# Adaptive-norm block with mLSTM and differential-attention branches and output projection

A Trainium2 kernel in Tile, and a series of changes to it. Each change is traced through the code, then its result is given.

`build` records operations into a `Program`, and `nc.issue(tc.nc)` then issues them to the five engines. The two large SBUF tiles `ar` and `af` are carved by offset into h groups, weights, attention buffers and scratch that share bytes at different times. Four groups of 512 tokens are loaded, normalised and transposed into hi and lo h parts by `load_x` and `make_h`. `phase_a` projects queries, keys, values and gates to DRAM for each half of the sequence, `attention` reads them back, and `phase_m`, `mlstm` and `out_proj` follow from the h parts that `spill_h` saved. Recorded reads and writes of shared bytes set the order, while `nc.hold` additionally places operations behind an earlier one.

## The inputs

The reference program's inputs, by name, type and shape:

~~~text
x: float32 [1, 2048, 1024]
c: float32 [1, 1024]
norm_w: float32 [1, 1024]
w_ada: float32 [1, 1024, 3072]
b_ada: float32 [1, 3072]
w_in: float32 [1, 1024, 9224]
b_i: float32 [1, 4]
b_f: float32 [1, 4]
conv_q_w: float32 [1, 4, 1024]
conv_k_w: float32 [1, 4, 1024]
m_norm_w: float32 [1, 1024]
lambda_q1: float32 [1, 64]
lambda_k1: float32 [1, 64]
lambda_q2: float32 [1, 64]
lambda_k2: float32 [1, 64]
a_norm_w: float32 [1, 128]
rel_bias: float32 [32, 8]
w_out: float32 [1, 2048, 1024]
final_norm_w: float32 [1024]
~~~

## The kernel

This version passes the check below. Parts that the changes do not touch are left out, as marked.

~~~python
import heapq
import numpy as np
import concourse.bass as bass
import concourse.tile as tile
from concourse import mybir
F32 = mybir.dt.float32
F32R = mybir.dt.float32r
AF = mybir.ActivationFunctionType
ALU = mybir.AluOpType
AX = mybir.AxisListType
PSUM = bass.MemoryType.PSUM
DRAM = bass.MemoryType.DRAM
P = 128
S = 2048
D = 1024
NT = S // P
KT = D // P
MH = 4
MD = 256
AH = 8
EPS = 1e-6
BIG = 1e30
C_MQ, C_MK, C_MV, C_MO, C_MZ, C_MI = 0, 1024, 2048, 3072, 4096, 5120
C_AQ = 5128
C_AK, C_AV, C_AZ = C_AQ + 1024, C_AQ + 2048, C_AQ + 3072
def bucket_table():
# ... lines 27 to 32 left out
    for xx in range(383):
        nn = 255 - xx
        if nn >= 0:
            t[b[nn], xx] = 1.0
        else:
            t[32, xx] = 1.0
    t[32, 383] = 1.0
    return t
NR = 36864
NF = 14888
HT = (0, 8192, 16384, 0)
KV = 8192
ATT = 24576
W0 = 28672
MST = 8192
SML = 10272
RAW = 11296
TMP = 13344
def shaped(a, shape):
    if len(shape) == 2:
        return a.rearrange("p (a b) -> p a b", a=shape[0])
    if len(shape) == 3:
        return a.rearrange("p (a b c) -> p a b c", a=shape[0], b=shape[1])
    return a
class Lane:
    def __init__(self, prog, name):
        self.prog, self.name = prog, name
    def __getattr__(self, method):
        def note(*args, **kwargs):
            self.prog.note(self.name, method, args, kwargs)
        return note
class Program:
    LANES = ("tensor", "vector", "scalar", "gpsimd", "sync")
    CELL = {"SB": 32, "PSUM": 512, "DRAM": 512}
    SELF = {"tensor": 0.0, "vector": 130.0, "scalar": 150.0, "gpsimd": 130.0, "sync": 0.0}
    CROSS = {"tensor": 420.0, "vector": 180.0, "scalar": 200.0, "gpsimd": 180.0, "sync": 100.0}
    def __init__(self):
        self.ops = []
        self.wrote, self.read = {}, {}
        self.hold = None
        for n in self.LANES:
            setattr(self, n, Lane(self, n))
# ... lines 75 to 102 left out
    def width(ap):
        n = 1
        for d in ap.shape[1:]:
            n *= d
        return n
# ... lines 108 to 205 left out
    def issue(self, nc):
        for k in self.order():
            lane, method, args, kwargs = self.ops[k][:4]
            getattr(getattr(nc, lane), method)(*args, **kwargs)
class K:
    def __init__(self, tc, ins, out):
        self.tc = tc
        self.nc = Program()
        self.i = ins
        self.out = out
    def r(self, off, shape):
        return shaped(self.ar[:, off:off + int(np.prod(shape))], shape)
    def f(self, off, shape, dt=F32, parts=P):
        a = self.af[0:parts, off:off + int(np.prod(shape))]
        return shaped(a if dt is F32 else a.bitcast(dt), shape)
    def split(self, hi, lo, src, scale=1.0, lo_eng=None):
        nc = self.nc
        nc.scalar.activation(hi, src, AF.Copy, scale=scale)
        hf = hi.bitcast(F32)
        if scale == 1.0:
            (lo_eng or nc.vector).tensor_tensor(lo, src, hf, op=ALU.subtract)
        else:
            nc.vector.scalar_tensor_tensor(lo, src, scale, hf, op0=ALU.mult, op1=ALU.subtract)
    def build(self):
        tc, nc = self.tc, self.nc
        with tc.tile_pool(name="cst", bufs=1) as cst, \
             tc.tile_pool(name="ps", bufs=1, space=PSUM) as ps, \
             tc.tile_pool(name="dr", bufs=1, space=DRAM) as dr, \
# ... lines 234 to 236 left out
            self.ar = cst.tile([P, NR], F32R, name="ar")
            self.af = cst.tile([P, NF], F32, name="af")
            self.banks()
            self.constants()
            self.columns()
            self.load_x(0)
            for g in range(4):
                self.adaln(g)
                at = len(nc.ops) - 1
                self.make_h(0, (2 * g, 2 * g + 1))
            nc.hold = at
            self.load_x(1)
            self.make_h(1)
            nc.hold = None
            self.hs = HT[0:2]
            mid = iter((lambda: (self.late_constants(), self.bias_tiles(), self.spill_h(0, 0)),
                        lambda: (self.out_gate(), self.gate_rows(0), self.spill_h(0, 1)),
                        lambda: (self.load_x(2), self.make_h(2), self.load_x(3), self.spill_h(1, 0)),
                        lambda: self.spill_h(1, 1)))
            self.phase_a(0, mid)
            self.make_h(3)
            self.hs = HT[2:4]
            self.attention(0)
            self.phase_a(1)
            for q in range(4):
                self.spill_h(2 + q // 2, q % 2)
            self.gate_rows(1)
            self.gates()
            self.attention(1)
            self.phase_m(0)
            self.phase_m(1)
            self.mlstm()
            self.out_proj()
            nc.issue(tc.nc)
    def scratch(self):
        dr = self.dr
        def d(name, shape):
            return dr.tile(shape, F32, name=name)
# ... lines 275 to 282 left out
        self.dG = [d(f"dG{t}", [P, 8, 512]) for t in range(4)]
        self.dH = [d(f"dH{t}", [2, P, KT, 512]) for t in range(4)]
        self.dC = [d(f"dC{t}", [P, 8, 512]) for t in range(4)]
        self.dB = d("dB", [P, D])
        self.dT = [d(f"dT{h}", [P * 513]) for h in range(AH)]
        self.dM = d("dM", [64, P])
    def banks(self):
        ps = self.ps
        self.ring = {
            "S": [ps.tile([P, 1024], F32, name=f"ps_S{j}") for j in range(2)],
            "tr": [ps.tile([P, 512], F32, name="ps_tr")],
            "pv": [ps.tile([P, 512], F32, name="ps_pv")],
            "pj": [ps.tile([P, 512], F32, name=f"ps_pj{j}") for j in range(2)],
        }
        self.ring["mm"] = [t[:, j * 512:(j + 1) * 512] for t in self.ring["S"] for j in range(2)]
        self.ring["hh"] = self.ring["mm"] + self.ring["tr"] + self.ring["pv"]
        self.turn = {t: 0 for t in self.ring}
    def psum(self, tag, name=None):
        r = self.ring[tag]
        self.turn[tag] += 1
        return r[self.turn[tag] % len(r)]
    def constants(self):
        nc, cst = self.nc, self.cst
        from concourse.masks import make_identity
        self.ident = cst.tile([P, P], F32, name="ident")
        make_identity(self.tc.nc, self.ident)
        self.ones = cst.tile([P, P], F32, name="ones")
        nc.gpsimd.memset(self.ones, 1.0)
        self.half = cst.tile([P, 8], F32, name="half")
        nc.gpsimd.memset(self.half, -0.5)
        self.tri = cst.tile([P, P], F32, name="tri")
        nc.gpsimd.affine_select(self.tri, self.ones, pattern=[[1, P]], compare_op=ALU.is_ge,
                                fill=0.0, base=0, channel_multiplier=-1)
        self.hst = cst.tile([P, 3, NT], F32, name="hst")
        self.halo = cst.tile([P, 16, 3], F32, name="halo")
        nc.gpsimd.memset(self.halo, 0.0)
    def late_constants(self):
        nc, cst = self.nc, self.cst
        cw = self.cols[:, 104:168]
        nc.vector.tensor_scalar(cw[:, 0:32], cw[:, 0:32], 1.0 / 64.0, None, op0=ALU.mult)
        self.cw = cw.rearrange("p (j k c) -> p j k c", j=2, k=4)
        self.mnw = self.cols[:, 96:104]
        nc.vector.tensor_scalar(self.mnw, self.mnw, 0.25, None, op0=ALU.mult)
        self.anw = self.cols[:, 168:169]
        nc.vector.tensor_scalar(self.anw, self.anw, 0.4, None, op0=ALU.mult)
        self.bif = cst.tile([P, 8], F32, name="bif")
        nc.sync.dma_start(out=self.bif[:, 0:4], in_=self.i["b_i"][0:1, :].to_broadcast([P, 4]))
        nc.sync.dma_start(out=self.bif[:, 4:8], in_=self.i["b_f"][0:1, :].to_broadcast([P, 4]))
        lq = self.f(MST, [4, 64])
        for j, nm in enumerate(("lambda_q1", "lambda_k1", "lambda_q2", "lambda_k2")):
            nc.sync.dma_start(out=lq[:, j, :], in_=self.i[nm][0:1, :].to_broadcast([P, 64]))
        lt = self.f(MST + 256, [2, 64])
        ls = cst.tile([P, 2], F32, name="ls")
        self.nlam = cst.tile([P, 1], F32, name="nlam")
        for j in range(2):
            nc.vector.tensor_tensor(lt[:, j, :], lq[:, 2 * j, :], lq[:, 2 * j + 1, :], op=ALU.mult)
        nc.vector.tensor_reduce(ls, lt, axis=AX.X, op=ALU.add)
        nc.scalar.activation(ls, ls, AF.Exp)
        nc.vector.tensor_tensor(self.nlam, ls[:, 1:2], ls[:, 0:1], op=ALU.subtract)
        nc.vector.tensor_scalar(self.nlam, self.nlam, -0.2, None, op0=ALU.add)
    def rsqrt(self, dst, src, scale, n, tmp):
        nc = self.nc
        nc.vector.tensor_scalar(tmp, src, scale, EPS, op0=ALU.mult, op1=ALU.add)
        nc.gpsimd.tensor_tensor(dst, tmp, self.half[:, :n], op=ALU.pow)
    def ht(self, slot, lo):
        return self.r(self.hs[slot] + lo * 4096, [KT, 512])
    def wring(self, lo):
        return self.r(W0 + lo * 3072, [KT, 3 * P])
    def columns(self):
        nc, cst = self.nc, self.cst
        self.cols = cst.tile([P, 169], F32, name="cols")
        i = self.i
        sets = (((0, i["c"][0]), (32, i["b_ada"][0, 0:2048]), (64, i["norm_w"][0]), (96, i["m_norm_w"][0])),
                ((0, i["conv_q_w"][0].rearrange("k c -> (k c)")), (32, i["conv_k_w"][0].rearrange("k c -> (k c)")),
                 (64, i["a_norm_w"][0])))
        for n, (vecs, parts) in enumerate(zip(sets, (104, 65))):
            rows = self.f(RAW + n * P, [P], parts=parts)
            if n == 0:
                nc.gpsimd.memset(rows, 0.0)
            for at, src in vecs:
                nc.sync.dma_start(out=rows[at:at + src.shape[0] // P, :], in_=src.rearrange("(k p) -> k p", p=P))
            pt = self.psum("pj")
            nc.tensor.transpose(pt[:, 0:parts], rows, self.ident[0:parts, 0:parts])
            nc.vector.tensor_copy(self.cols[:, 104 * n:104 * n + parts], pt[:, 0:parts])
        c8 = self.cols[:, 0:8]
        th = cst.tile([P, KT], F32, name="cth")
        nc.scalar.activation(th, c8, AF.Tanh, scale=0.5)
        self.sc = cst.tile([P, KT], F32, name="sc")
        nc.vector.scalar_tensor_tensor(self.sc, th, 1.0, c8, op0=ALU.add, op1=ALU.mult)
        nc.vector.tensor_scalar(self.sc, self.sc, 0.5, None, op0=ALU.mult)
        self.shift = cst.tile([P, KT], F32, name="shift")
        self.gsc = cst.tile([P, KT], F32, name="gsc")
    def adaln(self, g):
        nc = self.nc
        acc = self.f(SML + 512 * (g % 2), [2, 256])
        for s in range(2):
# ... lines 379 to 384 left out
            for j in range(4):
                k = 4 * s + j
                if k == 0:
                    nc.vector.tensor_scalar(acc, slab[:, j], self.sc[:, 0:1], None, op0=ALU.mult)
                else:
                    nc.vector.scalar_tensor_tensor(acc, slab[:, j], self.sc[:, k:k + 1], acc,
                                                   op0=ALU.mult, op1=ALU.add)
        pm = self.psum("pj")
        ks = slice(2 * g, 2 * g + 2)
        for q, dst in ((1, self.gsc), (0, self.shift)):
            for j in range(2):
                nc.tensor.matmul(pm[:, 2 * q + j:2 * q + j + 1], acc[:, q, j * P:(j + 1) * P], self.ones[:, 0:1],
                                 start=True, stop=True)
            nc.vector.tensor_tensor(dst[:, ks], pm[:, 2 * q:2 * q + 2],
                                    self.cols[:, 32 + 8 * q + 2 * g:34 + 8 * q + 2 * g], op=ALU.add)
        nc.vector.scalar_tensor_tensor(self.gsc[:, ks], self.gsc[:, ks], 1.0,
                                       self.cols[:, 64 + 2 * g:66 + 2 * g], op0=ALU.add, op1=ALU.mult)
    def load_x(self, tg):
        nc = self.nc
        x = self.i["x"][0]
        junk = self.f(TMP, [1024]) if tg else self.ring["S"][0]
        ss, tmp, rr = (self.hst[:, q, 4 * tg:4 * tg + 4] for q in range(3))
        for j in range(4):
            t = tg * 4 + j
            xt = self.f((0 if tg == 1 else 4096) + 1024 * j, [1024])
            nc.sync.dma_start(out=xt, in_=x[t * P:(t + 1) * P, :])
            nc.scalar.activation(junk, xt, AF.Square, accum_out=ss[:, j:j + 1])
            self.rsqrt(rr[:, j:j + 1], ss[:, j:j + 1], 1.0 / D, 1, tmp[:, j:j + 1])
            nc.vector.tensor_scalar(xt, xt, rr[:, j:j + 1], None, op0=ALU.mult)
    def make_h(self, tg, ks=range(KT)):
        nc = self.nc
        ybuf = [self.f((TMP if tg < 2 else 0) + 512 * j, [512]) for j in range(3)]
        xt = [self.f((0 if tg == 1 else 4096) + 1024 * j, [1024]) for j in range(4)]
        for k in ks:
            pt = self.psum("hh")
            for j in range(4):
                nc.tensor.transpose(pt[:, j * P:(j + 1) * P], xt[j][:, k * P:(k + 1) * P], self.ident)
            y = ybuf[k % 3]
            nc.scalar.activation(y, pt, AF.Identity, bias=self.shift[:, k:k + 1], scale=self.gsc[:, k:k + 1])
            hi, lo = (self.r(HT[tg] + 4096 * j, [KT, 512])[:, k, :] for j in range(2))
            if tg == 0 and k < 6:
                nc.scalar.activation(hi, y, AF.Copy)
            else:
                nc.vector.tensor_copy(hi, y)
            eng = nc.vector if k % 2 and (tg or k > 5) else nc.gpsimd
            eng.tensor_tensor(lo, y, hi.bitcast(F32), op=ALU.subtract)
    def spill_h(self, tg, lo):
        src = self.r(HT[tg] + 4096 * lo, [KT, 512]).bitcast(F32)
        for q in range(0, KT, 2):
            self.nc.sync.dma_start(out=self.dH[tg][lo][:, q:q + 2, :], in_=src[:, q:q + 2, :])
    def load_h(self, half):
        for tg in (2 * half, 2 * half + 1):
            for lo in range(2):
                self.nc.sync.dma_start(out=self.ht(tg % 2, lo).bitcast(F32), in_=self.dH[tg][lo])
    def out_gate(self):
        nc = self.nc
        ga, gb = self.f(4096, [1024]), self.f(5120, [1024])
        for k in range(KT):
            slab = self.f(6144 + 1024 * (k % 2), [1024])
            nc.sync.dma_start(out=slab, in_=self.i["w_ada"][0, k * P:(k + 1) * P, 2048:3072])
            if k == 0:
                nc.vector.tensor_scalar(ga, slab, self.sc[:, 0:1], None, op0=ALU.mult)
            else:
                nc.vector.scalar_tensor_tensor(ga, slab, self.sc[:, k:k + 1], ga, op0=ALU.mult, op1=ALU.add)
        nc.sync.dma_start(out=gb, in_=self.i["b_ada"][0:1, 2048:3072].to_broadcast([P, 1024]))
        for n in range(2):
            pg = self.psum("pv")
            cs = slice(n * 512, (n + 1) * 512)
            nc.tensor.matmul(pg, self.ones, ga[:, cs], start=True, stop=True)
            nc.vector.tensor_tensor(gb[:, cs], pg, gb[:, cs], op=ALU.add)
        nc.sync.dma_start(out=self.dB, in_=gb)
    def gate_rows(self, half):
        nc, cst = self.nc, self.cst
        G = self.r(34816, [KT, 16])
        if half == 0:
            gw = self.f(TMP + 1024, [KT, 8])
            nc.sync.dma_start(out=gw, in_=self.i["w_in"][0, :, C_MI:C_MI + 8].rearrange("(k p) c -> p k c", p=P))
            nc.vector.tensor_copy(G[:, :, 0:8], gw)
            nc.vector.tensor_tensor(G[:, :, 8:16], gw, G[:, :, 0:8].bitcast(F32), op=ALU.subtract)
            self.pre = cst.tile([P, NT, 8], F32, name="pre")
        gr = self.f(TMP, [1024], parts=16)
        for tg in range(2):
            pg = self.psum("tr")
            n = 0
            for k in range(KT):
                for lo in range(2):
                    nc.tensor.matmul(pg[0:16, :], G[:, k, :], self.ht(tg, lo)[:, k, :],
                                     start=(n == 0), stop=(n == 15))
                    n += 1
            nc.vector.tensor_copy(gr[:, tg * 512:(tg + 1) * 512], pg[0:16, :])
        pt = self.psum("tr")
        ptv = pt[:, 0:128].rearrange("p (c g) -> p c g", g=16)
        for c in range(8):
            nc.tensor.transpose(ptv[:, c, :], gr[:, c * P:(c + 1) * P], self.ident[0:16, 0:16])
        pre = self.pre[:, 8 * half:8 * half + 8, :]
        nc.vector.tensor_copy(pre, ptv[:, :, 8:16])
        nc.vector.tensor_tensor(pre, ptv[:, :, 0:8], pre, op=ALU.add)
    def gates(self):
        nc, cst = self.nc, self.cst
        ao = TMP
        def tmp_(n, parts=P):
            nonlocal ao
            a = self.f(ao, [n], parts=parts)
            ao += n
            return a
        pre = self.pre
        nc.vector.tensor_tensor(pre, pre, self.bif.unsqueeze(1).to_broadcast([P, NT, 8]), op=ALU.add)
        def t64(name):
            return cst.tile([P, 64], F32, name=name)
# ... lines 494 to 521 left out
        bl = cst.tile([64, 1], F32, name="bl")
# ... lines 523 to 538 left out
        mp = cst.tile([64, 1], F32, name="mp")
# ... lines 540 to 543 left out
        nc.tensor.transpose(p3[:, 0:64], cm, self.ident[0:64, 0:64])
        nc.tensor.matmul(p3[:, 64:192], self.ones[0:1, :], rows[:, 2:4, :], start=True, stop=True)
        mall = tmp_(192)
        nc.vector.tensor_copy(mall, p3[:, 0:192])
        self.g_u = u
        self.g_iw, self.g_fl, self.g_ws, self.g_dc = (t64(f"ge{j}") for j in range(4))
        M, mprev, ML = mall[:, 0:64], mall[:, 64:128], mall[:, 128:192]
        nc.vector.tensor_tensor(self.g_iw, mprev, M, op=ALU.subtract)
        nc.vector.tensor_tensor(self.g_fl, b, M, op=ALU.add)
        nc.vector.tensor_tensor(self.g_ws, u, ML, op=ALU.subtract)
        nc.vector.tensor_tensor(self.g_dc, mprev, ML, op=ALU.subtract)
        nc.scalar.activation(self.g_iw, self.g_iw, AF.Exp)
        nc.scalar.activation(self.g_fl, self.g_fl, AF.Exp, scale=-1.0)
        nc.scalar.activation(self.g_ws, self.g_ws, AF.Exp)
        nc.scalar.activation(self.g_dc, self.g_dc, AF.Exp)
    def load_w(self, c0, slot, ncol=P):
        nc = self.nc
        w = self.i["w_in"][0]
        for j in range(ncol // P):
            raw = self.f(RAW + (self.nw % 2) * 1024, [KT, P])
            self.nw += 1
            cs = slice((slot + j) * P, (slot + j + 1) * P)
            hi, lo = self.wring(0)[:, :, cs], self.wring(1)[:, :, cs]
            hold, nc.hold = nc.hold, None
            nc.sync.dma_start(out=raw, in_=w[:, c0 + j * P:c0 + (j + 1) * P].rearrange("(k p) c -> p k c", p=P))
            nc.hold = hold
            nc.scalar.activation(hi, raw, AF.Copy)
            nc.gpsimd.tensor_tensor(lo, raw, hi.bitcast(F32), op=ALU.subtract)
        cs = slice(slot * P, slot * P + ncol)
        return self.wring(0)[:, :, cs], self.wring(1)[:, :, cs]
    def proj_c(self, w, slot, name):
        nc = self.nc
        hi, lo = w
        pj = self.psum("pj", name)
        h0, h1 = self.ht(slot, 0), self.ht(slot, 1)
        for k in range(KT):
            nc.tensor.matmul(pj, hi[:, k, :], h0[:, k, :], start=(k == 0), stop=False)
            nc.tensor.matmul(pj, hi[:, k, :], h1[:, k, :], start=False, stop=False)
            nc.tensor.matmul(pj, lo[:, k, :], h0[:, k, :], start=False, stop=(k == KT - 1))
        return pj
    def proj_t(self, w, slot, j2, name):
        nc = self.nc
        hi, lo = w
        pj = self.psum("pj", name)
        h0, h1 = self.ht(slot, 0), self.ht(slot, 1)
        for j in range(2):
            ts = slice((2 * j2 + j) * P, (2 * j2 + j + 1) * P)
            o = pj[:, j * 256:(j + 1) * 256]
            for k in range(KT):
                nc.tensor.matmul(o, h0[:, k, ts], hi[:, k, :], start=(k == 0), stop=False)
                nc.tensor.matmul(o, h0[:, k, ts], lo[:, k, :], start=False, stop=False)
                nc.tensor.matmul(o, h1[:, k, ts], hi[:, k, :], start=False, stop=(k == KT - 1))
        return pj
    def phase_a(self, half, mid=iter(())):
        nc = self.nc
        if half == 0:
            self.nw, self.wa, self.wc = 0, 0, 2
        tgs = (2 * half, 2 * half + 1)
        st = 0
        def stage():
            nonlocal st
            st += 1
            o = MST + (st % 2) * 1024
            return self.f(o, [512], F32R), self.f(o + 512, [512], F32R)
        def head_qk(c0, slot, dst, scale, nm):
            w = self.load_w(c0, slot)
            for tg in tgs:
                pj = self.proj_c(w, tg % 2, f"ps_a{nm}_{tg}")
                hi, lo = stage()
                self.split(hi, lo, pj, scale)
                ts = slice(tg * 512, (tg + 1) * 512)
                nc.sync.dma_start(out=dst[0][:, ts], in_=hi.bitcast(F32))
                nc.sync.dma_start(out=dst[1][:, ts], in_=lo.bitcast(F32))
        def head_z(h, slot):
            w = self.load_w(C_AZ + P * h, slot)
            for tg in tgs:
                pj = self.proj_c(w, tg % 2, f"ps_az{h}_{tg}")
                hi, lo = stage()
                th, zg = hi.bitcast(F32), lo.bitcast(F32)
                nc.scalar.activation(th, pj, AF.Tanh, scale=0.5)
                nc.vector.scalar_tensor_tensor(zg, th, 1.0, pj, op0=ALU.add, op1=ALU.mult)
                nc.sync.dma_start(out=self.dZ[h][:, tg * 512:(tg + 1) * 512], in_=zg)
        a, c = self.wa, self.wc
        for pr in range(AH // 2):
            h0 = 2 * pr
            head_qk(C_AQ + P * h0, c, self.dQ[h0], -0.125, f"q{h0}")
            head_qk(C_AQ + P * (h0 + 1), a, self.dQ[h0 + 1], -0.125, f"q{h0 + 1}")
            head_qk(C_AK + P * h0, 1, self.dK[h0], 1.0, f"k{h0}")
            head_qk(C_AK + P * (h0 + 1), c, self.dK[h0 + 1], 1.0, f"k{h0 + 1}")
            w = self.load_w(C_AV + 256 * pr, min(a, 1), 256)
            for tg in tgs:
                for j2 in range(2):
                    pj = self.proj_t(w, tg % 2, j2, f"ps_av{pr}_{tg}_{j2}")
                    hi, lo = stage()
                    self.split(hi, lo, pj)
                    t0 = tg * 512 + j2 * 256
                    for s, buf in ((0, hi), (1, lo)):
                        bv = buf.bitcast(F32).rearrange("p (j h e) -> p j h e", j=2, h=2)
                        for hh in range(2):
                            nc.sync.dma_start(
                                out=self.dV[h0 + hh][s][t0:t0 + 256, :].rearrange("(j p) e -> p j e", p=P),
                                in_=bv[:, :, hh, :])
            head_z(h0, c)
            head_z(h0 + 1, 1)
            a, c = c, a
            for step in mid:
                nc.hold = len(nc.ops) - 1
                step()
                nc.hold = None
                break
        self.wa, self.wc = a, c
    def bias_tiles(self):
        nc, cst = self.nc, self.cst
        rb = cst.tile([33, AH], F32, name="rb")
        nc.gpsimd.memset(rb, BIG)
        rl = cst.tile([32, AH], F32, name="rl")
        nc.sync.dma_start(out=rb[0:32, :], in_=self.i["rel_bias"])
        nc.sync.dma_start(out=rl, in_=self.i["rel_bias"][31:32, :].to_broadcast([32, AH]))
        nc.vector.tensor_tensor(rb[0:32, :], rl, rb[0:32, :], op=ALU.subtract)
        tb = self.f(SML, [384], parts=33)
        nc.sync.dma_start(out=tb, in_=self.i["bucket_table"])
        lh = self.f(SML + 384, [P], parts=33)
        sb = self.f(SML + 512, [384])
        for h in range(AH):
            nc.vector.tensor_scalar(lh, self.ones[0:33, :], rb[:, h:h + 1], None, op0=ALU.mult)
            pb = self.psum("tr", f"ps_T{h}")
            nc.tensor.matmul(pb[:, 0:384], lh, tb, start=True, stop=True)
            nc.vector.tensor_copy(sb, pb[:, 0:384])
            dst = self.dT[h].rearrange("(p c) -> p c", c=513)[:, 0:384]
            nc.sync.dma_start(out=dst, in_=sb)
    def attention(self, half):
        nc, cst = self.nc, self.cst
        ke_ = S // 2 * (half + 1)
        Kt = self.r(KV, [2, S])
        Vt = self.r(KV + 4096, [2, NT, P])
        qbuf = [self.r(ATT + 1024 * j, [2, 2, 256]) for j in range(2)]
        wbuf = [(self.r(o, [512]), self.r(o + 512, [512]))
                for o in (ATT + 2048, ATT + 3072, 34944)]
        en = ke_
        ebuf = [self.f(en * j, [en]) for j in range(4)]
        T = self.f(SML, [256])
        zt = self.f(SML + 256, [256])
        sqb = self.f(SML + 512, [256])
        dg = self.r(35968, [2, 2, P])
        ones = self.r(36480, [P])
        rhl = self.r(36608, [2, 2])
        if half == 0:
            nc.vector.tensor_copy(ones, self.ones)
        c_ = self.f(SML + 768, [256])
        NS = 4
        if half == 0:
            self.nwb = 0
            self.at_small = (
                [cst.tile([P, 4], F32, name=f"mn{j}") for j in range(NS)],
                [cst.tile([P, 1], F32, name=f"nm{j}") for j in range(NS)],
                [cst.tile([P, 2, 2], F32, name=f"Z{j}") for j in range(NS)],
                [cst.tile([P, 2], F32, name=f"rZ{j}") for j in range(NS)],
                [cst.tile([P, 6], F32, name=f"ss{j}") for j in range(2)])
# ... lines 702 to 704 left out
        for h in range(AH):
            for m in range(2):
                for s in range(2):
                    nc.sync.dma_start(out=Kt[s * 64:(s + 1) * 64, m, 0:ke_].bitcast(F32),
                                      in_=self.dK[h][s][m * 64:(m + 1) * 64, 0:ke_])
            for s in range(2):
                nc.sync.dma_start(out=Vt[:, s, 0:ke_ // P].bitcast(F32),
                                  in_=self.dV[h][s][0:ke_, :].rearrange("(t p) e -> p t e", p=P))
            nc.sync.dma_start(out=T, in_=self.dT[h][127:127 + P * 512].rearrange("(p c) -> p c", c=512)[:, 0:256])
            for pi in range(4 * half, 4 * half + 4):
# ... lines 715 to 723 left out
                for bq in range(2):
# ... lines 725 to 732 left out
                    Z = Zt[sid]
# ... lines 734 to 778 left out
                for g in range(pi + 1):
                    last = g == pi
                    tr = self.psum("tr", f"ps_w{h}_{pi}_{g}")
                    blocks = [(2 * g, 0), (2 * g, 1)] + ([] if last else [(2 * g + 1, 0)]) + [(2 * g + 1, 1)]
                    for n, (kb, bq) in enumerate(blocks):
                        nc.tensor.transpose(tr[:, n * P:(n + 1) * P], w[bq][:, kb * P:(kb + 1) * P], self.ident)
                    nn = len(blocks) * P
                    hi, lo = wbuf[self.nwb % 3]
                    self.nwb += 1
                    nc.scalar.activation(hi[:, 0:nn], tr[:, 0:nn], AF.Copy)
                    nc.vector.tensor_tensor(lo[:, 0:nn], tr[:, 0:nn], hi[:, 0:nn].bitcast(F32), op=ALU.subtract)
                    for kk in range(2):
                        kb = 2 * g + kk
                        cs = slice(kk * 256, nn) if kk else slice(0, 256)
                        oo = o[:, 128:256] if (last and kk) else o
                        nc.tensor.matmul(oo, Vt[:, 0, kb, :], hi[:, cs], start=(g == 0 and kk == 0), stop=False)
                        nc.tensor.matmul(oo, Vt[:, 0, kb, :], lo[:, cs], start=False, stop=False)
                        nc.tensor.matmul(oo, Vt[:, 1, kb, :], hi[:, cs], start=False, stop=(last and kk == 1))
                nc.scalar.activation(sqb, o, AF.Square)
                ps = self.psum("tr", f"ps_ss{h}_{pi}")
                for bq in range(2):
                    nc.tensor.matmul(ps[:, bq:bq + 1], sqb[:, bq * P:(bq + 1) * P], self.ones[:, 0:1],
                                     start=True, stop=True)
                s6 = sst[pi % 2]
                self.rsqrt(s6[:, 2:4], ps[:, 0:2], 1.0 / P, 2, s6[:, 0:2])
                nc.vector.tensor_copy(rhl[:, 0, :], s6[:, 2:4])
                nc.vector.tensor_tensor(rhl[:, 1, :], s6[:, 2:4], rhl[:, 0, :].bitcast(F32), op=ALU.subtract)
                for lo in range(2):
                    for bq in range(2):
                        (nc.vector if lo else nc.gpsimd).tensor_scalar(
                            dg[:, lo, bq, :], self.ident, rhl[:, lo, bq:bq + 1].bitcast(F32), 1.0,
                            op0=ALU.mult, op1=ALU.mult)
                nc.vector.scalar_tensor_tensor(c_, o, self.anw, zt, op0=ALU.mult, op1=ALU.mult)
                for lo in range(2):
                    nc.tensor.matmul(pv[:, 256:512], ones, dg[:, lo], start=(lo == 0), stop=(lo == 1))
                nc.vector.tensor_tensor(c_, pv[:, 256:512], c_, op=ALU.mult)
                nc.sync.dma_start(out=self.dA[pi // 2][:, h, (pi % 2) * 256:(pi % 2 + 1) * 256], in_=c_)
    def phase_m(self, half):
        nc = self.nc
        bufs = [(self.f(MST + 1040 * j, [515]), self.f(MST + 1040 * j + 516, [512])) for j in range(2)]
        nb = 0
        def stage():
            nonlocal nb
            nb += 1
            return bufs[nb % 2]
        def conv(qk, hm, sub, slot):
            ct = 2 * hm + sub
            dst = self.dMK if qk else self.dMQ
            hl = self.halo[:, qk * 8 + ct, :]
            cw = self.cw[:, qk, :, ct:ct + 1]
            w = self.load_w((C_MK if qk else C_MQ) + P * ct, slot)
            for tg in range(2):
                pj = self.proj_c(w, tg, "")
                xin, acc = stage()
                nc.vector.tensor_copy(xin[:, 0:3], hl)
                nc.scalar.activation(xin[:, 3:515], pj, AF.Copy)
                nc.vector.tensor_copy(hl, xin[:, 512:515])
                nc.vector.tensor_scalar(acc, xin[:, 3:515], cw[:, 3], None, op0=ALU.mult)
# ... lines 837 to 842 left out
                nc.sync.dma_start(out=dst[2 * half + tg][:, ct, :], in_=acc)
        def value(hm, slot):
            w = self.load_w(C_MV + 256 * hm, slot, 256)
            for tg in range(2):
                for j2 in range(2):
                    pj = self.proj_t(w, tg, j2, "")
                    out = stage()[1]
                    nc.scalar.activation(out, pj, AF.Copy)
                    nc.sync.dma_start(
                        out=self.dMV[2 * half + tg][j2 * 256:(j2 + 1) * 256, hm, :]
                        .rearrange("(j p) e -> p j e", p=P),
                        in_=out.rearrange("p (j e) -> p j e", j=2))
# ... lines 855 to 880 left out
    def mlstm(self):
        nc, cst = self.nc, self.cst
        o = 0
        def alloc(*shape):
            nonlocal o
            a = self.f(o, list(shape))
            o += int(np.prod(shape))
            return a
# ... lines 889 to 900 left out
        sm = [cst.tile([P, 8, 4], F32, name=f"sm{j}") for j in range(2)]
        bst = cst.tile([P, 4, 6], F32, name="bst")
        mv = cst.tile([P, 4, 2], F32, name="mvt")
        for c in range(NT):
# ... lines 905 to 965 left out
            for h in range(MH):
                nc.vector.tensor_scalar(hn, num[:, h, 0:256], mv[:, h, 0:1], s[:, 6, h:h + 1],
                                        op0=ALU.subtract, op1=ALU.mult)
                pH = self.psum("mm")
                for dt in range(2):
                    nc.tensor.transpose(pH[:, dt * P:(dt + 1) * P], hn[:, dt * P:(dt + 1) * P], self.ident)
                for dt in range(2):
                    j = 2 * h + dt
                    nc.vector.scalar_tensor_tensor(gT[:, j, :], pH[:, dt * P:(dt + 1) * P],
                                                   self.mnw[:, j:j + 1], gT[:, j, :], op0=ALU.mult, op1=ALU.mult)
            nc.sync.dma_start(out=self.dC[g][:, :, cs], in_=gT)
    def out_proj(self):
        nc, cst = self.nc, self.cst
        gb = self.f(6944, [1024])
        stg = [self.f(o, [1024]) for o in (SML, MST, MST + 1024)]
        cat_f = [self.f(MST, [8, P]), self.f(MST + 1024, [8, P])]
        xt = self.f(RAW, [1024])
        fnw = self.f(RAW + 1024, [1024])
        junk = self.f(SML, [1024])
        ch, cl = self.r(32768, [16, P]), self.r(34816, [16, P])
        def wo(k, lo):
            return self.r((4, 5, 6, 7, 12, 13, 0, 1, 2, 3, 8, 9, 10, 11, 14, 15)[k] * 2048 + lo * 1024, [1024])
        nc.sync.dma_start(out=gb, in_=self.dB)
        nc.sync.dma_start(out=fnw, in_=self.i["final_norm_w"].rearrange("(o d) -> o d", o=1).to_broadcast([P, 1024]))
        for k in range(16):
            raw = stg[0 if k < 6 else k % 3]
            nc.sync.dma_start(out=raw, in_=self.i["w_out"][0, k * P:(k + 1) * P, :])
            nc.vector.tensor_tensor(raw, raw, gb, op=ALU.mult)
            nc.scalar.activation(wo(k, 0), raw, AF.Copy)
            nc.vector.tensor_tensor(wo(k, 1), raw, wo(k, 0).bitcast(F32), op=ALU.subtract)
        fs = [cst.tile([P, 3], F32, name=f"fs{j}") for j in range(2)]
        for c in range(NT):
            g, cs = c // 4, slice((c % 4) * P, (c % 4 + 1) * P)
            for m, src in ((0, self.dC), (1, self.dA)):
                nc.sync.dma_start(out=cat_f[m], in_=src[g][:, :, cs])
                for q in range(2):
                    fs_, rs = slice(4 * q, 4 * q + 4), slice(8 * m + 4 * q, 8 * m + 4 * q + 4)
                    nc.scalar.activation(ch[:, rs, :], cat_f[m][:, fs_, :], AF.Copy)
                    nc.gpsimd.tensor_tensor(cl[:, rs, :], cat_f[m][:, fs_, :], ch[:, rs, :].bitcast(F32),
                                            op=ALU.subtract)
            nc.sync.dma_start(out=xt, in_=self.i["x"][0, c * P:(c + 1) * P, :])
            for n in range(2):
                ns = slice(n * 512, (n + 1) * 512)
                po = self.psum("pj")
                for k in range(16):
                    nc.tensor.matmul(po, ch[:, k, :], wo(k, 0)[:, ns], start=(k == 0), stop=False)
# ... lines 1012 to 1019 left out
_INS = ["x", "c", "norm_w", "w_ada", "b_ada", "w_in", "b_i", "b_f", "conv_q_w", "conv_k_w",
        "m_norm_w", "lambda_q1", "lambda_k1", "lambda_q2", "lambda_k2", "a_norm_w",
        "rel_bias", "w_out", "final_norm_w"]
def kernel(**inputs):
# ... lines 1024 to 1029 left out
    for name, a in given.items():
        arrays[f"in_{name}_dram"] = a
        aps[name] = nc.dram_tensor(f"in_{name}_dram", a.shape, mybir.dt.from_np(a.dtype),
                                   kind="ExternalInput").ap()
    out = nc.dram_tensor("out_0_dram", (S, D), F32, kind="ExternalOutput").ap()
# ... lines 1035 to 1039 left out
~~~

## The check

Each version is built for the chip and then run in the instruction-level simulator with its race detector on. The run must end, and the outputs must be finite and agree with the reference within bounds. A version can fail by a data race (a PSUM bank conflict among them), a semaphore race, a deadlock, NaN or inf, wrong values, a read of memory that it has not written, or a refusal by the build. The simulator fills memory that was never written with NaN and refuses most reads of bytes that still belong to an earlier tile. Tile gives a tile its slot at its first write; tiles of one tag take their slots in the order in which the code first writes them, while other ready work may be reordered; a deadlock over slots is found when the kernel is built.

## Change 1, to the kernel above

~~~diff
--- before.py
+++ after.py
@@ -247,7 +247,6 @@
             nc.hold = at
             self.load_x(1)
             self.make_h(1)
-            nc.hold = None
             self.hs = HT[0:2]
             mid = iter((lambda: (self.late_constants(), self.bias_tiles(), self.spill_h(0, 0)),
                         lambda: (self.out_gate(), self.gate_rows(0), self.spill_h(0, 1)),
@@ -647,9 +646,7 @@
             head_z(h0 + 1, 1)
             a, c = c, a
             for step in mid:
-                nc.hold = len(nc.ops) - 1
                 step()
-                nc.hold = None
                 break
         self.wa, self.wc = a, c
     def bias_tiles(self):
@@ -684,11 +681,7 @@
         T = self.f(SML, [256])
         zt = self.f(SML + 256, [256])
         sqb = self.f(SML + 512, [256])
-        dg = self.r(35968, [2, 2, P])
-        ones = self.r(36480, [P])
-        rhl = self.r(36608, [2, 2])
-        if half == 0:
-            nc.vector.tensor_copy(ones, self.ones)
+        dgb = sqb
         c_ = self.f(SML + 768, [256])
         NS = 4
         if half == 0:
@@ -801,16 +794,11 @@
                                      start=True, stop=True)
                 s6 = sst[pi % 2]
                 self.rsqrt(s6[:, 2:4], ps[:, 0:2], 1.0 / P, 2, s6[:, 0:2])
-                nc.vector.tensor_copy(rhl[:, 0, :], s6[:, 2:4])
-                nc.vector.tensor_tensor(rhl[:, 1, :], s6[:, 2:4], rhl[:, 0, :].bitcast(F32), op=ALU.subtract)
-                for lo in range(2):
-                    for bq in range(2):
-                        (nc.vector if lo else nc.gpsimd).tensor_scalar(
-                            dg[:, lo, bq, :], self.ident, rhl[:, lo, bq:bq + 1].bitcast(F32), 1.0,
-                            op0=ALU.mult, op1=ALU.mult)
+                for bq in range(2):
+                    nc.gpsimd.tensor_scalar(dgb[:, bq * P:(bq + 1) * P], self.ident, s6[:, 2 + bq:3 + bq], 1.0,
+                                            op0=ALU.mult, op1=ALU.mult)
                 nc.vector.scalar_tensor_tensor(c_, o, self.anw, zt, op0=ALU.mult, op1=ALU.mult)
-                for lo in range(2):
-                    nc.tensor.matmul(pv[:, 256:512], ones, dg[:, lo], start=(lo == 0), stop=(lo == 1))
+                nc.tensor.matmul(pv[:, 256:512], self.ones, dgb, start=True, stop=True)
                 nc.vector.tensor_tensor(c_, pv[:, 256:512], c_, op=ALU.mult)
                 nc.sync.dma_start(out=self.dA[pi // 2][:, h, (pi % 2) * 256:(pi % 2 + 1) * 256], in_=c_)
     def phase_m(self, half):
~~~

The change drops the later assignments to `nc.hold` in `build` and `phase_a`, so the value `at` persists, and replaces the split `dg`/`ones` matmuls in `attention` with one fp32 matmul on `dgb`, an alias of `sqb`. Two things are to be checked: whether every operation issued under the persisting `nc.hold` still follows the producers of its data, and whether the `ps` matmuls read `sqb` before `dgb` is written.

`at` is `len(nc.ops) - 1` after the last `adaln`, the index of an operation already in the list, so everything held on it is recorded later and no circle can close. The kernel above records `make_h(0)`, the pairs of `phase_a` and all of `attention` with `nc.hold` at None; readers are tied to writers there through recorded accesses, `self.wrote` and `self.read`. Those accesses are unchanged for the `mid` steps: `lq` at `MST` shares bytes with `stage()`, `out_gate` precedes `load_x(2)` on 4096 to 8191 of `af`, and `make_h(2)` fills 16384 to 24575 of `ar`, outside groups 0 and 1. The `mid` steps lose only their later hold, and the persisting value removes no data order.

The two `ps` matmuls read the halves of `sqb`. `self.rsqrt` takes `ps[:, 0:2]`, which needs both, and the `dgb` writes take its result from `s6`. The fp32 matmul of `self.ones` with the diagonal then broadcasts each factor to all rows. Its `start=True` clears written-bits, not data (the Trainium skill, "PSUM — Partial Sum Buffer"), and the group in `o` is already closed.

Verdict: it passes the check.

Result: the version passed the check.

## Change 2, on top of change 1

~~~diff
--- before.py
+++ after.py
@@ -247,18 +247,21 @@
             nc.hold = at
             self.load_x(1)
             self.make_h(1)
-            self.hs = HT[0:2]
-            mid = iter((lambda: (self.late_constants(), self.bias_tiles(), self.spill_h(0, 0)),
-                        lambda: (self.out_gate(), self.gate_rows(0), self.spill_h(0, 1)),
-                        lambda: (self.load_x(2), self.make_h(2), self.load_x(3), self.spill_h(1, 0)),
-                        lambda: self.spill_h(1, 1)))
-            self.phase_a(0, mid)
+            self.spill_h(0)
+            self.spill_h(1)
+            self.phase_a(0)
+            self.gate_rows(0)
+            self.late_constants()
+            self.bias_tiles()
+            self.out_gate()
+            self.load_x(2)
+            self.load_x(3)
+            self.make_h(2)
             self.make_h(3)
-            self.hs = HT[2:4]
+            self.spill_h(2)
+            self.spill_h(3)
             self.attention(0)
             self.phase_a(1)
-            for q in range(4):
-                self.spill_h(2 + q // 2, q % 2)
             self.gate_rows(1)
             self.gates()
             self.attention(1)
@@ -344,7 +347,7 @@
         nc.vector.tensor_scalar(tmp, src, scale, EPS, op0=ALU.mult, op1=ALU.add)
         nc.gpsimd.tensor_tensor(dst, tmp, self.half[:, :n], op=ALU.pow)
     def ht(self, slot, lo):
-        return self.r(self.hs[slot] + lo * 4096, [KT, 512])
+        return self.r(slot * 8192 + lo * 4096, [KT, 512])
     def wring(self, lo):
         return self.r(W0 + lo * 3072, [KT, 3 * P])
     def columns(self):
@@ -405,32 +408,31 @@
         ss, tmp, rr = (self.hst[:, q, 4 * tg:4 * tg + 4] for q in range(3))
         for j in range(4):
             t = tg * 4 + j
-            xt = self.f((0 if tg == 1 else 4096) + 1024 * j, [1024])
+            xt = self.f(4096 * (1 - tg % 2) + 1024 * j, [1024])
             nc.sync.dma_start(out=xt, in_=x[t * P:(t + 1) * P, :])
             nc.scalar.activation(junk, xt, AF.Square, accum_out=ss[:, j:j + 1])
             self.rsqrt(rr[:, j:j + 1], ss[:, j:j + 1], 1.0 / D, 1, tmp[:, j:j + 1])
             nc.vector.tensor_scalar(xt, xt, rr[:, j:j + 1], None, op0=ALU.mult)
     def make_h(self, tg, ks=range(KT)):
         nc = self.nc
-        ybuf = [self.f((TMP if tg < 2 else 0) + 512 * j, [512]) for j in range(3)]
-        xt = [self.f((0 if tg == 1 else 4096) + 1024 * j, [1024]) for j in range(4)]
+        ybuf = [self.f((TMP if tg == 0 else MST) + 512 * j, [512]) for j in range(3)]
+        xt = [self.f(4096 * (1 - tg % 2) + 1024 * j, [1024]) for j in range(4)]
         for k in ks:
-            pt = self.psum("hh")
+            pt = self.psum("hh" if tg == 0 else "pj")
             for j in range(4):
                 nc.tensor.transpose(pt[:, j * P:(j + 1) * P], xt[j][:, k * P:(k + 1) * P], self.ident)
             y = ybuf[k % 3]
             nc.scalar.activation(y, pt, AF.Identity, bias=self.shift[:, k:k + 1], scale=self.gsc[:, k:k + 1])
-            hi, lo = (self.r(HT[tg] + 4096 * j, [KT, 512])[:, k, :] for j in range(2))
-            if tg == 0 and k < 6:
+            hi = self.ht(tg % 2, 0)[:, k, :]
+            if tg == 0:
                 nc.scalar.activation(hi, y, AF.Copy)
             else:
                 nc.vector.tensor_copy(hi, y)
-            eng = nc.vector if k % 2 and (tg or k > 5) else nc.gpsimd
-            eng.tensor_tensor(lo, y, hi.bitcast(F32), op=ALU.subtract)
-    def spill_h(self, tg, lo):
-        src = self.r(HT[tg] + 4096 * lo, [KT, 512]).bitcast(F32)
-        for q in range(0, KT, 2):
-            self.nc.sync.dma_start(out=self.dH[tg][lo][:, q:q + 2, :], in_=src[:, q:q + 2, :])
+            eng = nc.vector if k % 2 and tg else nc.gpsimd
+            eng.tensor_tensor(self.ht(tg % 2, 1)[:, k, :], y, hi.bitcast(F32), op=ALU.subtract)
+    def spill_h(self, tg):
+        for lo in range(2):
+            self.nc.sync.dma_start(out=self.dH[tg][lo], in_=self.ht(tg % 2, lo).bitcast(F32))
     def load_h(self, half):
         for tg in (2 * half, 2 * half + 1):
             for lo in range(2):
@@ -563,7 +565,7 @@
             self.nw += 1
             cs = slice((slot + j) * P, (slot + j + 1) * P)
             hi, lo = self.wring(0)[:, :, cs], self.wring(1)[:, :, cs]
-            hold, nc.hold = nc.hold, None
+            hold, nc.hold = nc.hold, (nc.hold if self.nw > 2 else None)
             nc.sync.dma_start(out=raw, in_=w[:, c0 + j * P:c0 + (j + 1) * P].rearrange("(k p) c -> p k c", p=P))
             nc.hold = hold
             nc.scalar.activation(hi, raw, AF.Copy)
@@ -593,7 +595,7 @@
                 nc.tensor.matmul(o, h0[:, k, ts], lo[:, k, :], start=False, stop=False)
                 nc.tensor.matmul(o, h1[:, k, ts], hi[:, k, :], start=False, stop=(k == KT - 1))
         return pj
-    def phase_a(self, half, mid=iter(())):
+    def phase_a(self, half):
         nc = self.nc
         if half == 0:
             self.nw, self.wa, self.wc = 0, 0, 2
@@ -645,9 +647,6 @@
             head_z(h0, c)
             head_z(h0 + 1, 1)
             a, c = c, a
-            for step in mid:
-                step()
-                break
         self.wa, self.wc = a, c
     def bias_tiles(self):
         nc, cst = self.nc, self.cst
@@ -671,11 +670,11 @@
     def attention(self, half):
         nc, cst = self.nc, self.cst
         ke_ = S // 2 * (half + 1)
-        Kt = self.r(KV, [2, S])
-        Vt = self.r(KV + 4096, [2, NT, P])
-        qbuf = [self.r(ATT + 1024 * j, [2, 2, 256]) for j in range(2)]
+        Kt = self.r(ATT, [2, S])
+        Vt = self.r(ATT + 4096, [2, NT, P])
+        qbuf = [self.r(ATT + 8192 + 1024 * j, [2, 2, 256]) for j in range(2)]
         wbuf = [(self.r(o, [512]), self.r(o + 512, [512]))
-                for o in (ATT + 2048, ATT + 3072, 34944)]
+                for o in (ATT + 10240, ATT + 11264, 34944, 35968)[:3]]
         en = ke_
         ebuf = [self.f(en * j, [en]) for j in range(4)]
         T = self.f(SML, [256])
@@ -972,7 +971,7 @@
         junk = self.f(SML, [1024])
         ch, cl = self.r(32768, [16, P]), self.r(34816, [16, P])
         def wo(k, lo):
-            return self.r((4, 5, 6, 7, 12, 13, 0, 1, 2, 3, 8, 9, 10, 11, 14, 15)[k] * 2048 + lo * 1024, [1024])
+            return self.r(((k + 8) % 16) * 2048 + lo * 1024, [1024])
         nc.sync.dma_start(out=gb, in_=self.dB)
         nc.sync.dma_start(out=fnw, in_=self.i["final_norm_w"].rearrange("(o d) -> o d", o=1).to_broadcast([P, 1024]))
         for k in range(16):
~~~

The change runs the former `mid` steps, apart from the spills, after `phase_a(0)`, fixes `ht` to two slots, and re-places the buffers of `attention` relative to an unchanged `ATT`. Two things are to be checked: whether the h slots filled by `make_h(2)` and `make_h(3)` keep their contents until `phase_a(1)` reads them, and whether `G` at 34816 holds the gate weights when `gate_rows(1)` reads it.

`ht` now gives 0 to 8191 of `ar` for slot 0 and 8192 to 16383 for slot 1. `make_h(2)` and `make_h(3)` fill them after `phase_a(0)` and `gate_rows(0)` have read groups 0 and 1. With `ATT` still 24576, `attention(0)` puts `Kt` at 24576, `Vt` at 28672, `qbuf` at 32768 and `wbuf` from 34816 upward. `load_w` writes 28672 to 34815 and reloads its weights before each use. Nothing enters 0 to 16383, so the h slots reach `phase_a(1)` intact.

`G` is `self.r(34816, [KT, 16])`, 128 elements at 34816 to 34943, filled only under `if half == 0`. The first `wbuf` entry starts at `ATT + 10240`, which is 34816. In `attention(0)`, `self.nwb` begins at 0, so the first `hi[:, 0:nn]`, with `nn` 384, is written over all of `G`, and every third group repeats this. `gate_rows(1)` reloads nothing and multiplies h by transposed attention weights in place of the gate columns. `pre` for tokens 1024 to 2047 is wrong, and with it the mLSTM output of the second half.

Verdict: it gives wrong values.

Result: the version gave wrong values.

~~~text
output 0 (1, 2048, 1024): relative error 7.027e-01 (under 2e-2 is asked for); farthest at (0, 2046, 229): -91.69805908203125 for 216.10653686523438
~~~

## Change 3, on top of change 1

~~~diff
--- before.py
+++ after.py
@@ -248,17 +248,16 @@
             self.load_x(1)
             self.make_h(1)
             self.hs = HT[0:2]
-            mid = iter((lambda: (self.late_constants(), self.bias_tiles(), self.spill_h(0, 0)),
-                        lambda: (self.out_gate(), self.gate_rows(0), self.spill_h(0, 1)),
-                        lambda: (self.load_x(2), self.make_h(2), self.load_x(3), self.spill_h(1, 0)),
-                        lambda: self.spill_h(1, 1)))
+            mid = iter((lambda: (self.late_constants(), self.bias_tiles(), self.spill_h(0), self.spill_h(1)),
+                        lambda: (self.out_gate(), self.gate_rows(0)),
+                        lambda: (self.load_x(2), self.make_h(2), self.load_x(3))))
             self.phase_a(0, mid)
             self.make_h(3)
             self.hs = HT[2:4]
             self.attention(0)
             self.phase_a(1)
-            for q in range(4):
-                self.spill_h(2 + q // 2, q % 2)
+            self.spill_h(2)
+            self.spill_h(3)
             self.gate_rows(1)
             self.gates()
             self.attention(1)
@@ -427,10 +426,9 @@
                 nc.vector.tensor_copy(hi, y)
             eng = nc.vector if k % 2 and (tg or k > 5) else nc.gpsimd
             eng.tensor_tensor(lo, y, hi.bitcast(F32), op=ALU.subtract)
-    def spill_h(self, tg, lo):
-        src = self.r(HT[tg] + 4096 * lo, [KT, 512]).bitcast(F32)
-        for q in range(0, KT, 2):
-            self.nc.sync.dma_start(out=self.dH[tg][lo][:, q:q + 2, :], in_=src[:, q:q + 2, :])
+    def spill_h(self, tg):
+        for lo in range(2):
+            self.nc.sync.dma_start(out=self.dH[tg][lo], in_=self.r(HT[tg] + 4096 * lo, [KT, 512]).bitcast(F32))
     def load_h(self, half):
         for tg in (2 * half, 2 * half + 1):
             for lo in range(2):
~~~

The change makes `spill_h` copy both halves of a group in whole transfers, and issues the spills of groups 0 and 1 in the first `mid` step. Two things are to be checked: whether `dH[0]` and `dH[1]` receive their data before `make_h(3)` and `attention(0)` reuse those regions, and whether the regions of groups 2 and 3 are intact when spilled after `phase_a(1)`.

`phase_a(0, mid)` runs four pairs and takes one step after each, so the three steps run after pairs 0, 1 and 2 and the fourth pair finds the iterator empty. The first step reads groups 0 and 1 from 0 to 16383 of `ar` into `dH[0]` and `dH[1]`; source and destination are both `[P, KT, 512]`. `phase_a(0)` only reads those bytes. `make_h(3)` writes 0 to 8191, and `attention(0)` loads `Kt` and `Vt` over 8192 to 16383; both are recorded after the spills, so each write waits for the DMA that reads the bytes. A completion semaphore at its full count means all data has landed (the Trainium skill, "DMA: Bandwidth & Descriptors").

Group 2 is at 16384 to 24575 and group 3 at 0 to 8191. `attention(0)` writes 8192 to 16383, 24576 to 28671 and, from 34944 on, its third `wbuf` entry. `phase_a(1)` writes weights at 28672 to 34815. Neither enters groups 2 or 3, and the spills come before `attention(1)`, so they copy what `make_h` left.

Verdict: it passes the check.

Result: the version passed the check.

## Change 4, on top of change 3

~~~diff
--- before.py
+++ after.py
@@ -40,9 +40,7 @@
     return t
 NR = 36864
 NF = 14888
-HT = (0, 8192, 16384, 0)
-KV = 8192
-ATT = 24576
+ATT = 16384
 W0 = 28672
 MST = 8192
 SML = 10272
@@ -247,17 +245,21 @@
             nc.hold = at
             self.load_x(1)
             self.make_h(1)
-            self.hs = HT[0:2]
-            mid = iter((lambda: (self.late_constants(), self.bias_tiles(), self.spill_h(0), self.spill_h(1)),
-                        lambda: (self.out_gate(), self.gate_rows(0)),
-                        lambda: (self.load_x(2), self.make_h(2), self.load_x(3))))
-            self.phase_a(0, mid)
+            self.spill_h(0)
+            self.spill_h(1)
+            self.phase_a(0)
+            self.gate_rows(0)
+            self.late_constants()
+            self.bias_tiles()
+            self.out_gate()
+            self.load_x(2)
+            self.load_x(3)
+            self.make_h(2)
             self.make_h(3)
-            self.hs = HT[2:4]
+            self.spill_h(2)
+            self.spill_h(3)
             self.attention(0)
             self.phase_a(1)
-            self.spill_h(2)
-            self.spill_h(3)
             self.gate_rows(1)
             self.gates()
             self.attention(1)
@@ -343,7 +345,7 @@
         nc.vector.tensor_scalar(tmp, src, scale, EPS, op0=ALU.mult, op1=ALU.add)
         nc.gpsimd.tensor_tensor(dst, tmp, self.half[:, :n], op=ALU.pow)
     def ht(self, slot, lo):
-        return self.r(self.hs[slot] + lo * 4096, [KT, 512])
+        return self.r(slot * 8192 + lo * 4096, [KT, 512])
     def wring(self, lo):
         return self.r(W0 + lo * 3072, [KT, 3 * P])
     def columns(self):
@@ -404,31 +406,31 @@
         ss, tmp, rr = (self.hst[:, q, 4 * tg:4 * tg + 4] for q in range(3))
         for j in range(4):
             t = tg * 4 + j
-            xt = self.f((0 if tg == 1 else 4096) + 1024 * j, [1024])
+            xt = self.f(4096 * (1 - tg % 2) + 1024 * j, [1024])
             nc.sync.dma_start(out=xt, in_=x[t * P:(t + 1) * P, :])
             nc.scalar.activation(junk, xt, AF.Square, accum_out=ss[:, j:j + 1])
             self.rsqrt(rr[:, j:j + 1], ss[:, j:j + 1], 1.0 / D, 1, tmp[:, j:j + 1])
             nc.vector.tensor_scalar(xt, xt, rr[:, j:j + 1], None, op0=ALU.mult)
     def make_h(self, tg, ks=range(KT)):
         nc = self.nc
-        ybuf = [self.f((TMP if tg < 2 else 0) + 512 * j, [512]) for j in range(3)]
-        xt = [self.f((0 if tg == 1 else 4096) + 1024 * j, [1024]) for j in range(4)]
+        ybuf = [self.f((TMP if tg == 0 else MST) + 512 * j, [512]) for j in range(3)]
+        xt = [self.f(4096 * (1 - tg % 2) + 1024 * j, [1024]) for j in range(4)]
         for k in ks:
-            pt = self.psum("hh")
+            pt = self.psum("hh" if tg == 0 else "pj")
             for j in range(4):
                 nc.tensor.transpose(pt[:, j * P:(j + 1) * P], xt[j][:, k * P:(k + 1) * P], self.ident)
             y = ybuf[k % 3]
             nc.scalar.activation(y, pt, AF.Identity, bias=self.shift[:, k:k + 1], scale=self.gsc[:, k:k + 1])
-            hi, lo = (self.r(HT[tg] + 4096 * j, [KT, 512])[:, k, :] for j in range(2))
-            if tg == 0 and k < 6:
+            hi = self.ht(tg % 2, 0)[:, k, :]
+            if tg == 0:
                 nc.scalar.activation(hi, y, AF.Copy)
             else:
                 nc.vector.tensor_copy(hi, y)
-            eng = nc.vector if k % 2 and (tg or k > 5) else nc.gpsimd
-            eng.tensor_tensor(lo, y, hi.bitcast(F32), op=ALU.subtract)
+            eng = nc.vector if k % 2 and tg else nc.gpsimd
+            eng.tensor_tensor(self.ht(tg % 2, 1)[:, k, :], y, hi.bitcast(F32), op=ALU.subtract)
     def spill_h(self, tg):
         for lo in range(2):
-            self.nc.sync.dma_start(out=self.dH[tg][lo], in_=self.r(HT[tg] + 4096 * lo, [KT, 512]).bitcast(F32))
+            self.nc.sync.dma_start(out=self.dH[tg][lo], in_=self.ht(tg % 2, lo).bitcast(F32))
     def load_h(self, half):
         for tg in (2 * half, 2 * half + 1):
             for lo in range(2):
@@ -561,7 +563,7 @@
             self.nw += 1
             cs = slice((slot + j) * P, (slot + j + 1) * P)
             hi, lo = self.wring(0)[:, :, cs], self.wring(1)[:, :, cs]
-            hold, nc.hold = nc.hold, None
+            hold, nc.hold = nc.hold, (nc.hold if self.nw > 2 else None)
             nc.sync.dma_start(out=raw, in_=w[:, c0 + j * P:c0 + (j + 1) * P].rearrange("(k p) c -> p k c", p=P))
             nc.hold = hold
             nc.scalar.activation(hi, raw, AF.Copy)
@@ -591,7 +593,7 @@
                 nc.tensor.matmul(o, h0[:, k, ts], lo[:, k, :], start=False, stop=False)
                 nc.tensor.matmul(o, h1[:, k, ts], hi[:, k, :], start=False, stop=(k == KT - 1))
         return pj
-    def phase_a(self, half, mid=iter(())):
+    def phase_a(self, half):
         nc = self.nc
         if half == 0:
             self.nw, self.wa, self.wc = 0, 0, 2
@@ -643,9 +645,6 @@
             head_z(h0, c)
             head_z(h0 + 1, 1)
             a, c = c, a
-            for step in mid:
-                step()
-                break
         self.wa, self.wc = a, c
     def bias_tiles(self):
         nc, cst = self.nc, self.cst
@@ -669,11 +668,11 @@
     def attention(self, half):
         nc, cst = self.nc, self.cst
         ke_ = S // 2 * (half + 1)
-        Kt = self.r(KV, [2, S])
-        Vt = self.r(KV + 4096, [2, NT, P])
-        qbuf = [self.r(ATT + 1024 * j, [2, 2, 256]) for j in range(2)]
+        Kt = self.r(ATT, [2, S])
+        Vt = self.r(ATT + 4096, [2, NT, P])
+        qbuf = [self.r(ATT + 8192 + 1024 * j, [2, 2, 256]) for j in range(2)]
         wbuf = [(self.r(o, [512]), self.r(o + 512, [512]))
-                for o in (ATT + 2048, ATT + 3072, 34944)]
+                for o in (ATT + 10240, ATT + 11264, 34944, 35968)[:3]]
         en = ke_
         ebuf = [self.f(en * j, [en]) for j in range(4)]
         T = self.f(SML, [256])
@@ -970,7 +969,7 @@
         junk = self.f(SML, [1024])
         ch, cl = self.r(32768, [16, P]), self.r(34816, [16, P])
         def wo(k, lo):
-            return self.r((4, 5, 6, 7, 12, 13, 0, 1, 2, 3, 8, 9, 10, 11, 14, 15)[k] * 2048 + lo * 1024, [1024])
+            return self.r(((k + 8) % 16) * 2048 + lo * 1024, [1024])
         nc.sync.dma_start(out=gb, in_=self.dB)
         nc.sync.dma_start(out=fnw, in_=self.i["final_norm_w"].rearrange("(o d) -> o d", o=1).to_broadcast([P, 1024]))
         for k in range(16):
~~~

The change sets `ATT` to 16384, lays the `attention` buffers out from there, fixes `ht` to two slots, and runs the former `mid` steps, apart from the spills, after `phase_a(0)`. Two things are to be checked: whether `attention(0)` leaves both h slots and `G` unchanged for `phase_a(1)` and `gate_rows(1)`, and whether the `xt` rows from `load_x(2)` and `load_x(3)` both survive until `make_h` reads them.

The h slots are 0 to 8191 and 8192 to 16383 of `ar`, and `G` is the 128 elements from 34816. With `ATT` at 16384, `Kt` takes 16384 to 20479, `Vt` 20480 to 24575, the two `qbuf` entries 24576 to 26623, and `wbuf` 26624, 27648 and 34944, 1024 elements each. The slots end where `Kt` begins, and `G` ends at 34943, one element below the third `wbuf` entry. `load_w` in `phase_a(1)` writes 28672 to 34815, up to but not into `G`. `phase_a(1)` and `gate_rows(1)` therefore read groups 2 and 3 and the weights as first written.

`load_x(2)` writes `af` 4096 to 8191 and `load_x(3)` writes 0 to 4095, with `junk` at 13344. `make_h` uses the same expression `4096 * (1 - tg % 2)`, and its `ybuf` for both groups is 8192 to 9727. `out_gate`, which also uses 4096 to 8191, is recorded before `load_x(2)`. Neither `make_h` writes a row block, and the h it produces goes into `ar`, so both sets of rows stay whole.

Verdict: it passes the check.

Result: the version passed the check.

## Change 5, to the kernel above

~~~diff
--- before.py
+++ after.py
@@ -406,7 +406,7 @@
         ss, tmp, rr = (self.hst[:, q, 4 * tg:4 * tg + 4] for q in range(3))
         for j in range(4):
             t = tg * 4 + j
-            xt = self.f((0 if tg == 1 else 4096) + 1024 * j, [1024])
+            xt = self.f(4096 * (1 - tg % 2) + 1024 * j, [1024])
             nc.sync.dma_start(out=xt, in_=x[t * P:(t + 1) * P, :])
             nc.scalar.activation(junk, xt, AF.Square, accum_out=ss[:, j:j + 1])
             self.rsqrt(rr[:, j:j + 1], ss[:, j:j + 1], 1.0 / D, 1, tmp[:, j:j + 1])
~~~

The change makes `load_x` choose the offset of `xt` by the parity of `tg`, so group 3 is loaded at offset 0 of `af`. Two things are to be checked: whether `make_h(tg)` reads its rows from where `load_x(tg)` wrote them for every `tg`, and whether the rows at offset 0 and the `ybuf` buffers there never hold live data at the same time.

`load_x` now writes its rows at 4096, 0, 4096 and 0 of `af` for `tg` 0, 1, 2 and 3. `make_h` keeps `0 if tg == 1 else 4096`, so it reads 4096, 0, 4096 and 4096. Groups 0, 1 and 2 agree. For `tg` = 3 the normalised rows of tokens 1536 to 2047 lie at 0 to 4095, while `make_h(3)` transposes 4096 to 8191. Those bytes were last written by `load_x(2)`: `out_gate`, which also uses them, ran in the step before it, and the `stage()` and `raw` buffers of `phase_a` start at `MST` = 8192 or above. Group 3's h is therefore built from tokens 1024 to 1535.

At offset 0, `make_h(1)` has its `ybuf` at `TMP`, apart from its rows. `make_h(2)` uses `ybuf` at 0 to 1535 before `load_x(3)` writes there, and `make_h(3)` overwrites part of group 3's rows, which no transpose reads. That overlap destroys nothing in use. `phase_a(1)`, `gate_rows(1)` and the spill of group 3 take finite h belonging to other tokens, and output rows from 1536 on are wrong.

Verdict: it gives wrong values.

Result: the version gave wrong values.

~~~text
output 0 (1, 2048, 1024): relative error 7.065e-01 (under 2e-2 is asked for); farthest at (0, 1920, 984): -285.3887939453125 for 95.33280181884766
~~~
